# A change to a kernel

A Trainium2 kernel in raw Bass for eight cores. Each change is traced through the code before it is run; then its result is given, and at the end why.

## The inputs

From the reference program:

~~~python
D_MODEL = 1024
BATCH = 8
SEQ = 2048
DEPTH = 1
CHUNK = 128
A_GROUPS = 8
A_GROUP_DIM = D_MODEL // A_GROUPS
A_WIDTH = A_GROUPS * A_GROUP_DIM
B_HEADS = 16
B_HEAD_DIM = D_MODEL // B_HEADS
B_WIDTH = B_HEADS * B_HEAD_DIM
DILATED_PATTERNS = ((128, 1), (512, 4), (2048, 16))
N_BRANCHES = 2
D_FF = 4 * D_MODEL
EPS = 1e-6
IN_SPLITS = (A_WIDTH, 2 * A_WIDTH, 2 * A_WIDTH + B_WIDTH, 2 * A_WIDTH + 2 * B_WIDTH,
             2 * A_WIDTH + 3 * B_WIDTH, 2 * A_WIDTH + 3 * B_WIDTH + D_MODEL)
IN_COLS = 2 * A_WIDTH + 3 * B_WIDTH + N_BRANCHES * D_MODEL
kernel_name = "hybrid_gmlp_dilated_alibi_block"
def setup_inputs(seed: int = 0) -> dict:
    key = jax.random.key(seed)
    ks = jax.random.split(key, 20)
    f32 = jnp.float32
    def nrm(k, shape, scale):
        return jax.random.normal(k, shape, f32) * scale
    def gain(k, n):
        return 1.0 + nrm(k, (DEPTH, n), 0.02)
    return {
        "x": nrm(ks[0], (BATCH, SEQ, D_MODEL), 1.0),
        "norm_mix_pre": gain(ks[1], D_MODEL),
        "w_in": nrm(ks[2], (DEPTH, D_MODEL, IN_COLS), D_MODEL ** -0.5),
        "b_gate": nrm(ks[3], (DEPTH, N_BRANCHES, D_MODEL), 0.02),
        "ln_v_g": gain(ks[4], A_WIDTH),
        "ln_v_b": nrm(ks[5], (DEPTH, A_WIDTH), 0.02),
        "w_s": nrm(ks[6], (DEPTH, A_GROUPS, CHUNK, CHUNK), 0.5 * CHUNK ** -0.5),
        "b_s": 1.0 + nrm(ks[7], (DEPTH, A_GROUPS, CHUNK), 0.02),
        "w_a_proj": nrm(ks[8], (DEPTH, A_WIDTH, D_MODEL), A_WIDTH ** -0.5),
        "w_b_proj": nrm(ks[9], (DEPTH, B_WIDTH, D_MODEL), B_WIDTH ** -0.5),
        "w_out": nrm(ks[10], (DEPTH, D_MODEL, D_MODEL), D_MODEL ** -0.5),
        "norm_mix_post": gain(ks[11], D_MODEL),
        "norm_ffn_pre": gain(ks[12], D_MODEL),
        "w_ff1": nrm(ks[13], (DEPTH, D_MODEL, D_FF), D_MODEL ** -0.5),
        "w_ff2": nrm(ks[14], (DEPTH, D_FF, D_MODEL), D_FF ** -0.5),
        "norm_ffn_post": gain(ks[15], D_MODEL),
    }
~~~

## The kernel

This version passes the check below. Parts that the changes do not touch are left out, as marked.

~~~python
import math
from contextlib import ExitStack
import numpy as np
import ml_dtypes
import concourse.bass as bass
import concourse.mybir as mybir
from concourse.bass_utils import run_bass_kernel_spmd
F32 = mybir.dt.float32
BF16 = mybir.dt.bfloat16
AF = mybir.ActivationFunctionType
ALU = mybir.AluOpType
EPS = 1e-6
SEQ = 2048
DM = 1024
# ... lines 15 to 21 left out
    def wait_ge(self, sem, v):
        if v > self.past.get(id(sem), 0):
            self.e.wait_ge(sem, v)
            self.past[id(sem)] = v
FIRST = ("w6 g0 w16 t0 w4 t1 w4 t2 w4 t3 w6 k0 t4 q0 t5 w4 t6 v0 t7 v1 k1 t8 q1 t9 t10 v2 t11 v3 k2 t12 q2 t13 t14 v4 t15 v5 "
         "k3 q3 v6 v7").split()
FIRST_ACT = "s0 s1 s2 c0 s3 s4 c2 s5 s6 s7 s8 c4 s9 s10 c6 s11 s12 s13 c8 s14 s15 c10 c12 c14".split()
FIRST_DVE = ("x0 x1 x2 c1 x3 x4 c3 x5 x6 k0 x7 K0 q0 c5 x8 x9 v0 c7 v1 x10 x11 k1 x12 q1 c9 x13 v2 c11 x14 v3 x15 k2 c13 K1 q2 "
             "K2 v4 c15 v5 k3 K3 q3 v6 v7").split()
# ... lines 31 to 39 left out
PJ += [("r", n, hf) for n in range(NRAW) for hf in range(2)]
# ... lines 41 to 52 left out
def width(p, blocks):
    if p == 0:
        return 512 if blocks[1] < 15 else 384
    if p == 1:
        return 512 if blocks[1][1] < 3 else 384
# ... lines 58 to 68 stand in the diff
def abank(n):
    return (6, 7) if n % 2 else (4, 5)
GPE = []
for _it in range(28):
    if _it == 0:
# ... lines 74 to 88 stand in the diff
    r = []
    for R in range(g0, 18):
        for g, j in ((R, 0), (R - 2, 5), (R - 1, 3), (R, 1), (R - 2, 6), (R - 1, 4), (R, 2)):
# ... lines 92 to 98 stand in the diff
def prod_order(s, o):
    return [(h, p) for h in range(2) for p in range(4)] if o < 5 + (s == 0) else [(h, p) for p in range(4) for h in range(2)]
# ... lines 101 to 107 stand in the diff
    nc = bass.Bass("TRN2", target_bir_lowering=False)
    def din(name, shape, dt=F32):
        return nc.dram_tensor(name, list(shape), dt, kind="ExternalInput").ap()
    x_d = din("x", [SEQ, DM])
# ... lines 112 to 126 left out
    out_d = nc.dram_tensor("out", [SEQ, DM], F32, kind="ExternalOutput").ap()
    vscr_d = nc.dram_tensor("v_scr", [4, 4, 128, 4, 384], BF16).ap()
    x1_d = nc.dram_tensor("x1_scr", [16, 128, DM], F32).ap()
# ... lines 130 to 146 left out
    def ps(b):
        return psall[:, b, :]
# ... lines 149 to 166 left out
    KT = [buf("KT%d" % i, (120 + 4 * i) * K, [2048]) for i in range(2)]
# ... lines 168 to 216 left out
    hid = buf("hid", 0, [16, 2, 1024])
    TB = buf("TB", 96 * K, [3, 4, 512])
    S1 = buf("S1", 108 * K, [16, 512])
    gfin = buf("gfin", 124 * K, [1024], F32)
# ... lines 221 to 245 left out
    d_c0, d_grow, d_ws, d_bs, d_gain, d_gfin = [sem("d_" + n) for n in ("c0", "grow", "ws", "bs", "gain", "gfin")]
# ... lines 247 to 251 left out
    s_vi, s_pi, s_gn, s_gb, s_sq, s_rs, s_xn, s_tr, s_hta, s_htd = [
# ... lines 253 to 255 left out
    s_hc, s_va, s_ge, s_bn, s_rv, s_nb, s_gc, s_bx, s_u, s_ug, s_gm, s_gt, s_ya = [
# ... lines 257 to 259 left out
    s_o, s_os, s_or, s_op, s_oa, s_oq, s_o2, s_on, s_ot, s_oc = [
        sem("s_" + n) for n in ("o", "os", "or", "op", "oa", "oq", "o2", "on", "ot", "oc")]
    s_f = sems("s_f", 7)
    s_sn1, s_sn2, s_sn3, s_re, s_e0, s_e1, s_e2, s_rl, s_hd, s_ts = [
        sem("s_" + n) for n in ("sn1", "sn2", "sn3", "re", "e0", "e1", "e2", "rl", "hd", "ts")]
    s_w2, s_sb, s_s1, s_ac, s_fs, s_ga, s_fr, s_fi = [sem("s_" + n) for n in ("w2", "sb", "s1", "ac", "fs", "ga", "fr", "fi")]
# ... lines 266 to 275 left out
    def tensor(e):
# ... lines 277 to 292 left out
        def project(G):
            kind, a, b = PJ[G]
            bk = (7, 6)[G % 2]
# ... lines 296 to 318 left out
        def scores(n):
# ... lines 320 to 327 left out
            for i, blk in enumerate(blocks):
                for hh in range(2):
                    rows = slice(64 * hh, 64 * hh + 64)
                    qv = view(QT[d], rows)
                    if p == 0:
                        w = 16 if blk < 15 else 8
                        kk, qq, n0, nn = KT0[d][rows, 128 * blk:128 * blk + 128], qv[:, :, 8 * blk:8 * blk + w], 256 * i, 16 * w
                    elif p == 1:
# ... lines 336 to 338 left out
                        qq, n0, nn = qv[:, 4 * c:4 * c + 4, 32 * m:32 * m + w], 256 * i, 4 * w
                    else:
                        kk, qq, n0, nn = view(KT[d], rows)[:, blk, :], qv[:, blk, :], 128 * i, 128
                    t = mm(psall[:, sb + hh, n0:n0 + nn], kk, qq, i == 0, i == len(blocks) - 1)
            t.then_inc(s_s, 1)
        def pv(hp, c):
# ... lines 345 to 360 left out
            for n2 in range(2):
                s.wait_ge(s_mk, 20 * hp + 8 + 3 * c + n2 + 1)
                for i in range(2):
                    b = 2 * n2 + i
                    w = 64 if b < 3 else 32
                    for hh in range(2):
                        r = PT12[(3 * idx + n2) % NP12][:, hh, 256 * i:256 * i + 4 * w]
# ... lines 368 to 370 left out
            for a in range(4):
                for hh in range(2):
                    m = mm(ps(4 + hh)[:, 128 * a:128 * a + 128], stg[sd][:, 4 * c + a, hj, 64 * hh:64 * hh + 128],
                           PT12[(3 * idx + 2) % NP12][:, hh, 128 * a:128 * a + 128], False, a == 3)
            m.then_inc(s_pt1, 1)
        G = 0
        for t in FIRST:
            n = int(t[1:])
            if t[0] == "w":
                s.wait_ge(s_pi, 1)
                for _ in range(n):
                    mm(ps(2), warm[:, 0:128], warm[:], True, True)
            elif t[0] == "g":
                s.wait_ge(s_vi, 2)
                s.wait_ge(d_grow, 16)
                for hf in range(2):
                    mm(ps(6 + hf), ones1[0:1, :], grow[0:1, 512 * hf:512 * hf + 512], True, True).then_inc(s_gn, 1)
# ... lines 388 to 409 left out
        for t in UPE:
            n = int(t[1:])
            if t[0] == "u":
                g, w = UU[n]
                bk = UBANK[n]
                before = [k for k in range(n) if UBANK[k] == bk]
                if before:
                    s.wait_ge(s_ug, before[-1] + 1)
                elif bk < 4:
                    s.wait_ge(s_ex, 160)
                if bk in (2, 3) and n in (10, 11):
                    s.wait_ge(s_gb, 10)
                if bk in (4, 5):
                    s.wait_ge(s_ge, 2 * 14 + 2)
                s.wait_ge(*((d_wu[g // 2], 32) if g < 4 else (d_wu[2], 64)))
                for kc in range(8):
                    m = mm(ps(bk), wu[g][:, kc, :], hT[:, kc, 512 * w:512 * w + 512], kc == 0, kc == 7)
                m.then_inc(s_u, 1)
            elif t[0] == "a":
# ... lines 429 to 434 left out
                for hf in range(2):
                    if n >= 9:
                        s.wait_ge(s_ge, 2 * (n - 2) + hf + 1)
                    for kc in range(8):
                        m = mm(ps(abank(n)[hf]), hc[:, kc, :], wva[:, kc, 512 * hf:512 * hf + 512], kc == 0, kc == 7)
                    m.then_inc(s_va, 1)
            elif t[0] == "B":
                s.wait_ge(s_vi, 7)
                s.wait_ge(s_pi, 4)
                s.wait_ge(s_ug, 6)
                for hf in range(2):
                    mm(ps(2 + hf), onesf[:], wsTf[:, 512 * hf:512 * hf + 512], True, True).then_inc(s_gn, 1)
            else:
                g, n4 = UORD[n // 4], n % 4
                s.wait_ge(s_gc, 16)
                if n < 2:
                    s.wait_ge(s_ge, 32)
                s.wait_ge(s_gt, n - 1)
                po = ps(6 + n % 2).rearrange("p (t b m) -> p t b m", t=16, b=4)
                for bi in range(4):
                    m = mm(po[:, :, bi, :], gc[:, (4 * n4 + bi + 6) % 16, 128 * g:128 * g + 128], wsT[:, g, :].rearrange("p (t m) -> p t m", t=16),
# ... lines 456 to 458 left out
        rot = [(int(t[1:3]), int(t[4])) for t in GPE if t[0] == "p" and t[1:3] in ("28", "29", "30", "31")]
        def gate_done(it, j):
            s.wait_ge((s_th[0], s_th[1], s_m2, s_m3)[j], it + 1)
        def ffn1(n, j, ba, bb):
            h, g = n // 16, n % 16
            n1, n2 = slice(1024 * h, 1024 * h + 512), slice(1024 * h + 512, 1024 * h + 1024)
            idx = ring_index(h, 1, g)
            wt = r1[ring_slot(idx)]
            first = [i for i in range(idx + 1) if ring_slot(i) == ring_slot(idx)]
            s.wait_ge(d_ra[ring_slot(idx)], 16 * len(first))
            if j >= 2 and j != 5:
                s.wait_ge(d_rb[ring_slot(idx)], 16 * len([i for i in first if i % 30 < 16]))
            bk = (ba, bb, ba, bb, ba, ba, bb)[j]
            if j == 2:
                s.wait_ge(s_sn1, n + 1)
            elif j == 4:
                s.wait_ge(s_sn2, n + 1)
            elif j == 5:
                s.wait_ge(s_sn3, n + 1)
            elif j == 3:
                s.wait_ge(s_e0, n + 1)
            elif j == 6:
                s.wait_ge(s_e1, n + 1)
            if j < 2:
                s.wait_ge(s_oc, 8 * h + 4)
            else:
                s.wait_ge(s_ts, 4 * h + {2: 2, 3: 1, 4: 3, 5: 4, 6: 4}[j])
            for kc in range(4):
# ... lines 487 to 494 stand in the diff
                bk = obank(i)
                before = [k for k in range(i) if obank(k) == bk]
                if before:
                    s.wait_ge(s_oa if before[-1] < NEARLY else s_op, before[-1] + 1)
                elif bk == (4, 5):
                    gate_done(27, 0)
                    gate_done(27, 1)
                elif bk == (6, 7):
                    gate_done(27, 2)
                    gate_done(27, 3)
# ... lines 505 to 513 stand in the diff
            before = [k for k in range(i) if tbank(k) == tbank(i)]
            if before:
                s.wait_ge(s_oc, before[-1] + 1)
            elif tbank(i) == 3:
                gate_done(26, 3)
            else:
                for r in rot[-3:]:
                    gate_done(*r)
            transposes(tbank(i), xn3[0 if i < NEARLY else i % 2]).then_inc(s_ot, 1)
        for t in GPE:
            if t[0] == "p":
                it, j = int(t[1:].split(".")[0]), int(t[-1])
                cb, w = it // 4, it % 4
                if it < 28:
                    bk = 4 * (it % 2) + j
                    if it < 2:
                        used = [k for k in range(32) if UBANK[k] == bk]
                        if used:
                            s.wait_ge(s_ug, used[-1] + 1)
# ... lines 533 to 536 left out
                else:
                    r = rot.index((it, j))
                    bk = r % 3
                    if r >= 3:
                        gate_done(*rot[r - 3])
                    else:
                        gate_done(26, bk)
                s.wait_ge(d_wg[cb % 2], 16 * (cb // 2 + 1))
                if j == 2:
                    s.wait_ge(s_ya, 32)
                elif j == 3:
                    s.wait_ge(s_nm, 64)
                for kc in range(8):
# ... lines 550 to 565 stand in the diff
        A = {"A11": lambda g, c: hid[:, g, 0, c], "A12": lambda g, c: hid[:, g, 1, c],
             "A22": lambda g, c: hid[:, g, 1, 512 + c.start:512 + c.stop],
# ... lines 568 to 588 stand in the diff
                        else:
                            s.wait_ge(s_oc, 16)
                    else:
                        s.wait_ge(*{0: (s_fi, 4), 2: (s_fi, 8), 4: (s_ac, 10), 6: (s_ac, 12)}[ba])
                ffn1(n, j, ba, bb)
            for o, (nm, src, q, bank0, start) in enumerate(PROD):
                for hh, p in prod_order(h, o):
# ... lines 596 to 598 left out
                    bk = bank0 + p
                    if o == 0:
                        s.wait_ge(s_hd, 32 * h + 16 * hh + 16)
                        if hh == 0:
                            last = [g for g in range(g0, 16) if pairs[(g - g0) % 4][0] == p // 2 * 2][-1]
                            s.wait_ge(s_e2 if p % 2 else s_re, 16 * h + last + 1)
# ... lines 605 to 619 left out
                    for g in range(8):
                        m = mm(ps(bk), A[nm](8 * hh + g, slice(128 * p, 128 * p + 128)), (r2[slot])[:, g, :],
                               start and hh == 0 and g == 0, hh == 1 and g == 7)
                    m.then_inc(s_w2, 1)
    def scalar(e):
        s = Stream(e)
        def square(out, src, acc):
            return e.activation(out=out, in_=src, func=AF.Square, accum_out=acc)
        s.wait_ge(s_vi, 1)
        e.activation(out=stat[:, 63:64], in_=stat[:, 62:63], func=AF.Exp)
        for t in FIRST_ACT:
            n = int(t[1:])
            if t[0] == "s":
                s.wait_ge(d_x[n % NX], 16 * (n // NX + 1))
                s.wait_ge(s_sq, n)
                square(junk[:], xt[n % NX][:], stat[:, n:n + 1]).then_inc(s_sq, 1)
            else:
                s.wait_ge(s_tr, n + 1)
                e.activation(out=hT[:, :, 128 * n:128 * n + 128], in_=ps((4, 5, 0, 1)[n % 4]).bitcast(BF16).rearrange("p (k t) -> p k t", k=8),
# ... lines 639 to 670 left out
        for t in UACT:
            n = int(t[1:])
            if t[0] == "u":
                g, w = UU[n]
                s.wait_ge(s_u, n + 1)
                e.activation(out=yaT[:, g, 512 * w:512 * w + 512], in_=ps(UBANK[n]), func=AF.Gelu_apprx_tanh).then_inc(s_ug, 1)
            elif t[0] == "a":
                s.wait_ge(s_gc, n - 2)
                for hf in range(2):
                    hs = slice(512 * hf, 512 * hf + 512)
                    if n < NRAW:
                        s.wait_ge(s_pc, PJI["r", n, hf] + 1)
                        src = raw[n][:, hs]
                    else:
                        s.wait_ge(s_va, 2 * (n - NRAW) + hf + 1)
# ... lines 686 to 692 left out
        def tanh(it, j):
# ... lines 694 to 696 left out
            bk = 4 * (it % 2) + j
            if it >= 28:
                bk = [t for t in GPE if t[0] == "p" and t[1:3] in ("28", "29", "30", "31")].index("p%d.%d" % (it, j)) % 3
            e.activation(out=sg[it % 2][j][:], in_=ps(bk), func=AF.Tanh, scale=0.5,
                         bias=small[:, bg_c + 8 * j + cb:bg_c + 8 * j + cb + 1]).then_inc(s_th[j], 1)
        def snap(dst, bk, sig):
            e.activation(out=dst[:], in_=ps(bk), func=AF.Copy).then_inc(sig, 1)
        def ffn1(n, j, bk):
            h, g = n // 16, n % 16
            s.wait_ge(s_f[j], n + 1)
            if j == 5:
                e.activation(out=hid[:, g, 1, 0:512], in_=ps(bk), func=AF.Relu).then_inc(s_re, 1)
                return
            k = {0: 0, 2: 1, 4: 2}[j]
            users = (s_e0, s_e2, s_e1)
            if n < NMIX:
                q = 3 * g + k
                if q >= 8:
                    s.wait_ge(users[(q - 8) % 3], (q - 8) // 3 + 1)
                dst = sne[q % 8]
            else:
                dst = snap_buf(h, g, k)
                if h == 0 and g == NMIX:
                    s.wait_ge(d_x1[2], 16)
                    s.wait_ge(s_on, 3)
                if (h == 0 and g >= NMIX + 4) or (h == 1 and g >= 4):
                    s.wait_ge(users[k], n - 3)
                elif h == 1:
                    i = (3 * g + k + 8) % 12
                    s.wait_ge(s_fi, 2 * (i - 8) + 2 if i >= 8 else 8 + 2 * (i % 4) + 2)
            snap(dst, bk, (s_sn1, s_sn2, s_sn3)[k])
        def snap_buf(h, g, k):
            return sn[(3 * (g - NMIX) + k) % 12] if h == 0 else sn[(3 * g + k + 8) % 12]
        def square_sum(h, o, p):
            q = 16 * h + 4 * (1, 4, 5, 6).index(o) + p
            s.wait_ge(s_fs, q)
            if o == 5:
                s.wait_ge(s_w2, f2count(h, o, 1, p))
                src = ps(p)
# ... lines 736 to 739 left out
            square(junk4[:], src, st[p][:, col:col + 1]).then_inc(s_fs, 1)
# ... lines 741 to 743 left out
        for t in OACT:
            if t[0] == "h":
                tanh(int(t[1:3]), int(t[-1]))
            elif t[0] in "1234":
                ffn1(int(t[2:]), {"1": 0, "2": 2, "3": 4, "4": 5}[t[0]], 0)
            else:
# ... lines 750 to 761 stand in the diff
                if h == 1 and q == 0:
                    square_sum(0, 6, 3)
            for o in range(7):
                for p in range(4):
                    if o in (0, 3, 4):
                        s.wait_ge(s_w2, f2count(h, o, 1, p))
                        if o == 0:
                            s.wait_ge(s_e2, 16 * h + 16)
# ... lines 770 to 775 left out
    def out_act(s, e, square, kind, i):
        u = st[i % 4]
        early = i < NEARLY
        if kind == "s":
            s.wait_ge(s_o, i + 1)
            s.wait_ge(s_or, 2 * i - 6)
            s.wait_ge(s_os, i)
            b0 = obank(i)[0]
            square(junk5[0 if early else 1][:], psall[:, b0:b0 + 2, :].rearrange("p b c -> p (b c)"), u[:, 0:1]).then_inc(s_os, 1)
        elif kind == "q":
            s.wait_ge(s_oa, i + 1)
            s.wait_ge(s_o2, 2 * i - 6)
            s.wait_ge(s_oq, i)
            square(junk6[0 if early else 1][:], xo[xslot[i]][:], u[:, 5:6]).then_inc(s_oq, 1)
        else:
            s.wait_ge(s_ot, i + 1)
            e.activation(out=h2T[:, :, 128 * i:128 * i + 128], in_=ps(tbank(i)).bitcast(BF16).rearrange("p (k t) -> p k t", k=8),
                         func=AF.Copy).then_inc(s_oc, 1)
    def vector(e):
        s = Stream(e)
        def tt(out, a, b, op):
            return e.tensor_tensor(out=out, in0=a, in1=b, op=op)
        def stt(out, a, sc, b, op0, op1):
            return e.scalar_tensor_tensor(out=out, in0=a, scalar=sc, in1=b, op0=op0, op1=op1)
        e.memset(stat[:], 0.0).then_inc(s_vi, 1)
        e.memset(ones1[0:1, :], 1.0).then_inc(s_vi, 1)
        for i in range(2):
            e.memset(stg[i][:, :, :, 64:128], 1.0).then_inc(s_vi, 1)
        for hf in range(2):
            s.wait_ge(s_gn, hf + 1)
            e.tensor_copy(out=gbc[:, 512 * hf:512 * hf + 512], in_=ps(6 + hf)).then_inc(s_gb, 1)
        s.wait_ge(d_c0, 32)
        e.tensor_scalar(out=small[:, bg_c:bg_c + 16], in0=small[:, bg_c:bg_c + 16], scalar1=0.5, scalar2=1.0, op0=ALU.mult,
                        op1=ALU.mult).then_inc(s_vi, 1)
# ... lines 810 to 822 left out
        def copy_k0(hp, w):
            s.wait_ge(s_pc, PJI["k", hp, w] + 1)
            o0 = KT0[hp % 2][:].rearrange("p (b t m a) -> p t a b m", b=16, t=4, a=4)[:, w]
            k = KT[hp % 2][:, 512 * w:512 * w + 512].rearrange("p (a m) -> p a m", a=4)
            e.tensor_copy(out=o0, in_=k.rearrange("p a (b m) -> p a b m", b=16)).then_inc(s_k0, 1)
        G = 0
        for t in FIRST_DVE:
            n = int(t[1:])
            if t[0] == "x":
# ... lines 832 to 835 left out
                stt(xn[n % NXN][:], xt[n % NX][:], stat[:, 16 + n:17 + n], gbc[:], ALU.mult, ALU.mult).then_inc(s_xn, 1)
            elif t[0] == "c":
                s.wait_ge(s_tr, n + 1)
                e.tensor_copy(out=hT[:, :, 128 * n:128 * n + 128],
                              in_=ps((4, 5, 0, 1)[n % 4]).bitcast(BF16).rearrange("p (k t) -> p k t", k=8)).then_inc(s_htd, 1)
# ... lines 841 to 845 left out
        def mask(n):
# ... lines 847 to 860 left out
            if p == 2:
                f = lambda t: t[:, :, :].rearrange("p h (a q) -> p h a q", a=4)
                tt(f(pt), f(et), eb[:, :, 512:640].unsqueeze(2).broadcast_to([128, 2, 4, 128]), ALU.mult).then_inc(s_mk, 1)
            elif W == 512:
                f = lambda t: t[:, :, :].rearrange("p h (a q) -> p h a q", a=2)
                tt(f(pt), f(et), eb[:, :, 256 * p:256 * p + 256].unsqueeze(2).broadcast_to([128, 2, 2, 256]), ALU.mult).then_inc(s_mk, 1)
            else:
                o0 = 256 * p
# ... lines 869 to 871 left out
                tt(f(pt), f(et), eb[:, :, o0:o0 + 256].rearrange("p h (a q) -> p h a q", a=a)[:, :, :, 0:w], ALU.mult).then_inc(s_mk, 1)
        def norms(idx):
            hp, c = idx // 4, idx % 4
            s.wait_ge(s_rx, idx + 1)
            for hh in range(2):
                lo = 64 * hh
                tt(ybT[lo:lo + 64, hp, 512 * c:512 * c + 512], psr(4 + hh, lo, lo + 64), Lr[idx % 2][lo:lo + 64, :], ALU.mult).then_inc(s_nm, 1)
# ... lines 879 to 910 left out
        def stats(n):
            b = bst[n % 4]
            s.wait_ge(s_gc, n - 3)
            for hf in range(2):
                s.wait_ge(s_ge, 2 * n + hf + 1)
                e.bn_stats(out=b[:, 6 * hf:6 * hf + 6], in_=gv[n % 3][:, 512 * hf:512 * hf + 512]).then_inc(s_bn, 1)
            s.wait_ge(s_bn, 3 * n + 2)
            e.bn_aggr(out=b[:, 12:14], in_=b[:, 0:12]).then_inc(s_bn, 1)
        for t in UDVE:
# ... lines 920 to 922 left out
            elif t[0] == "N":
# ... lines 924 to 926 left out
                stt(b[:, 14:15], b[:, 12:13], -1.0, b[:, 15:16], ALU.mult, ALU.mult).then_inc(s_nb, 1)
            elif t == "W0":
                s.wait_ge(d_ws, 32)
                w = wsTf[:].rearrange("p (g t) -> p g t", g=8)
                tt(w, w, maskt[:].unsqueeze(1).broadcast_to([128, 8, 128]), ALU.mult).then_inc(s_vi, 1)
            elif t == "W1":
                s.wait_ge(s_vi, 6)
                e.tensor_copy(out=wsT[:].rearrange("p g t -> p (g t)"), in_=wsTf[:]).then_inc(s_vi, 1)
            elif t[0] == "B":
                s.wait_ge(d_bs, 16)
                for g in range(8):
                    s.wait_ge(s_gn, 2 + g // 4 + 1)
                    c = slice(128 * g, 128 * g + 128)
                    stt(BS[:, c], ps(2 + g // 4)[:, 128 * (g % 4):128 * (g % 4) + 128], small[:, lb_c + g:lb_c + g + 1], BS[:, c], ALU.mult,
                        ALU.add).then_inc(s_gb, 1)
# ... lines 942 to 949 left out
        for m0 in range(0, 32, 2):
            for m in (m0, m0 + 1):
# ... lines 952 to 955 left out
                stt(tmpm[m % 2][:], ps(6 + m % 2), small[:, lg_c + g:lg_c + g + 1], Rx[:, g, :], ALU.mult, ALU.add).then_inc(s_gt, 1)
            for m in (m0, m0 + 1):
                g, n4 = UORD[m // 4], m % 4
                s.wait_ge(s_ug, 4 * (m // 4) + 4)
                s.wait_ge(s_gt, m + 1)
                y = yv[:, g, :, 32 * n4:32 * n4 + 32]
                tt(y, y, tmpm[m % 2][:].rearrange("p (t q) -> p t q", t=16), ALU.mult).then_inc(s_ya, 1)
        rot = [(int(t[1:3]), int(t[4])) for t in GPE if t[0] == "p" and t[1:3] in ("28", "29", "30", "31")]
        def merge(it):
            cb, w = it // 4, it % 4
            bk = [4 * (it % 2) + j if it < 28 else rot.index((it, j)) % 3 for j in range(4)]
# ... lines 967 to 969 left out
            stt(g[1][:], g[1][:], 1.0, ps(bk[3]), ALU.add, ALU.mult).then_inc(s_m3, 1)
# ... lines 971 to 973 left out
            stt(m[:], g[0][:], 1.0, ps(bk[2]), ALU.add, ALU.mult).then_inc(s_m2, 1)
            s.wait_ge(s_m3, it + 1)
            s.wait_ge(s_m2, it + 1)
            tt(merged[:, cb, 512 * w:512 * w + 512], m[:], g[1][:], ALU.add).then_inc(s_mg, 1)
        def weight_sums(n):
# ... lines 979 to 983 left out
            ops = ((4, 0, 3, ALU.add), (5, 4, 1, ALU.subtract), (6, 1, 0, ALU.subtract), (7, 2, 5, ALU.subtract)) if n < 16 else (
                (4, 0, 1, ALU.subtract), (5, 3, 4, ALU.subtract), (6, 3, 0, ALU.subtract), (7, 2, 5, ALU.subtract))
            for q in (0, 2, 1, 3):
# ... lines 987 to 991 left out
                tt(b[:, o, :], b[:, a, :], b[:, c, :], op).then_inc(s_cb, 1)
        def ffn1(n, k, bk):
            h, g = n // 16, n % 16
            if n < NMIX:
                a = [sne[(3 * g + j) % 8] for j in range(3)]
            elif h == 0:
                a = [sn[(3 * (g - NMIX) + j) % 12] for j in range(3)]
            else:
                a = [sn[(3 * g + j + 8) % 12] for j in range(3)]
            if k == 0:
                if n == 8:
                    s.wait_ge(s_ot, 16)
                    s.wait_ge(s_oq, 16)
                    for i in range(7):
                        s.wait_ge(d_x1[i], 16 * xslot.count(i))
                if n == 0:
                    s.wait_ge(s_gp[1], 32)
                s.wait_ge(s_f[1], n + 1)
                s.wait_ge(s_sn1, n + 1)
                tt(hid[:, g, 0, 0:512], ps(bk), a[0][:], ALU.add).then_inc(s_e0, 1)
            elif k == 1:
                s.wait_ge(s_f[3], n + 1)
                s.wait_ge(s_sn3, n + 1)
                tt(hid[:, g, 1, 512:1024], ps(bk), a[2][:], ALU.add).then_inc(s_e1, 1)
# ... lines 1016 to 1032 stand in the diff
            n1, n2 = slice(1024 * h, 1024 * h + 512), slice(1024 * h + 512, 1024 * h + 1024)
            s.wait_ge(s_oc, 8 * h + 8)
            if h:
                s.wait_ge(s_f[2], 16)
                s.wait_ge(s_f[3], 16)
                s.wait_ge(s_f[5], 16)
# ... lines 1039 to 1041 left out
            if k == 0:
                m = tt(TB[:, 0], h2T[:, 0:4, n2], h2T[:, 0:4, n1], ALU.subtract)
            elif k == 1:
                m = tt(TB[:, 1], h2T[:, 4:8, n2], TB[:, 0], ALU.subtract)
            elif k == 2:
                m = tt(h2T[:, 0:4, n2], h2T[:, 4:8, n2], h2T[:, 0:4, n2], ALU.subtract)
            else:
                m = tt(TB[:, 2], h2T[:, 4:8, n1], TB[:, 1], ALU.subtract)
            m.then_inc(s_ts, 1)
        def out_row(kind, i):
            u, x_ = st[i % 4], xo[xslot[i]]
            b0 = obank(i)[0]
            pp = psall[:, b0:b0 + 2, :].rearrange("p b c -> p (b c)")
            if kind == "p":
                s.wait_ge(s_or, 2 * i + 2)
                s.wait_ge(d_gain, 32)
                if i < NEARLY:
                    m = stt(pp, pp, u[:, 4:5], gpost[:], ALU.mult, ALU.mult)
                else:
                    s.wait_ge(s_oa, i - 1)
                    if i == NEARLY:
                        s.wait_ge(s_gp[3], 32)
                    m = stt(tp[i % 2][:], pp, u[:, 4:5], gpost[:], ALU.mult, ALU.mult)
                m.then_inc(s_op, 1)
            elif kind == "a":
                s.wait_ge(s_op, i + 1)
                s.wait_ge(d_x[xslot[i]], 32 + 16 * xslot[:i + 1].count(xslot[i]))
                tt(x_[:], pp if i < NEARLY else tp[i % 2][:], x_[:], ALU.add).then_inc(s_oa, 1)
            else:
                s.wait_ge(s_o2, 2 * i + 2)
                s.wait_ge(d_gain, 32)
                s.wait_ge(s_oa, i + 1)
                b = 0 if i < NEARLY else i % 2
                before = [k for k in range(i) if (0 if k < NEARLY else k % 2) == b]
                if before:
                    s.wait_ge(s_ot, before[-1] + 1)
                stt(xn3[b][:], x_[:], u[:, 7:8], gpre[:], ALU.mult, ALU.mult).then_inc(s_on, 1)
# ... lines 1079 to 1082 left out
        for t in ODVE:
            if t[0] == "b":
                weight_sums(int(t[1:]))
            elif t[0] == "m":
                merge(int(t[1:]))
# ... lines 1088 to 1102 stand in the diff
            s.wait_ge(s_w2, f2count(h, o, 1, p))
            s.wait_ge(s_sb, 12 * h + (0, 8, 4)[q] + p + 1)
            tt(d[:], ps(4 + p), d[:], ALU.add).then_inc(s_ac, 1)
        def gained(h, o, p):
            q = (1, 4, 5, 6).index(o)
            hf = 1 if o in (4, 6) else 0
            src = ps(p) if o == 5 else sn[(0, 8, 0, 4)[q] + p][:]
            s.wait_ge(s_fs, 16 * h + 4 * q + p + 1)
            s.wait_ge(s_vi, 8)
            tt(src, src, gfin[:, 512 * hf:512 * hf + 512], ALU.mult).then_inc(s_ga, 1)
        def fin(h, o, p):
            u = (h, o, p)
            c0 = 12 if o == 5 else 8
# ... lines 1116 to 1118 left out
            for hf in range(2):
                src = (ps(p), sn[8 + p][:])[hf] if o == 5 else (sn[p][:], sn[4 + p][:])[hf]
                x_ = xi_half(u, hf)
                stt(x_, src, st[p][:, c0 + 3:c0 + 4], x_, ALU.mult, ALU.add).then_inc(s_fi, 1)
        def end_half(h):
            fin(h, 6, 2)
            gained(h, 6, 3)
# ... lines 1126 to 1132 stand in the diff
                if q == 0:
                    s.wait_ge(s_hd, 32 * h + 8 * g4 + 8)
                    if h:
                        s.wait_ge(s_w2, 40)
                    tt(S1[:, gs, :], hid[:, gs, 0, 512:1024], hid[:, gs, 1, 512:1024], ALU.add).then_inc(s_s1, 1)
                else:
                    s.wait_ge(s_s1, w0 + 2 * g4 + 1)
                    tt(hid[:, gs, 0, 512:1024], hid[:, gs, 0, 0:512], hid[:, gs, 0, 512:1024], ALU.subtract).then_inc(s_s1, 1)
            for q, (g, j) in enumerate(rounds(g0)):
                n, bb = 16 * h + g, pairs[(g - g0) % 4][1]
# ... lines 1143 to 1157 stand in the diff
                    gained(h, 1, p - 1)
            gained(h, 1, 3)
            for hh in range(2):
                for p in range(4):
# ... lines 1162 to 1164 left out
                    tt(S1[:, gs, c], S1[:, gs, c], hid[:, gs, 0, c], ALU.subtract).then_inc(s_s1, 1)
                    s.wait_ge(s_s1, q + 1)
                    s.wait_ge(s_w2, f2count(h, 1, hh, p))
                    tt(hid[:, gs, 1, c], hid[:, gs, 1, c], S1[:, gs, c], ALU.subtract).then_inc(s_s1, 1)
# ... lines 1169 to 1189 left out
    def gpsimd(e):
        s = Stream(e)
        def rstd(src, mid, dst, sc, eps, half, sig, count):
            e.tensor_scalar(out=mid, in0=src, scalar1=sc, scalar2=eps, op0=ALU.mult, op1=ALU.add).then_inc(sig, 1)
# ... lines 1194 to 1321 left out
        for t in OACT:
            i = int(t[1:]) if t[0] in "sq" else 0
            u = st[i % 4]
            if t[0] == "s":
                s.wait_ge(s_os, i + 1)
                s.wait_ge(s_op, i - 3)
# ... lines 1328 to 1335 left out
        def factor(h, o, p):
            u, c0, q = st[p], 12 if o == 5 else 8, 16 * h + 8 * (o == 6) + 2 * p
            s.wait_ge(s_fs, 16 * h + 4 * (o - 3) + p + 1)
            e.tensor_scalar(out=u[:, c0 + 2:c0 + 3], in0=u[:, c0:c0 + 1], scalar1=u[:, c0 + 1:c0 + 2], scalar2=DM * EPS, op0=ALU.add,
                            op1=ALU.add).then_inc(s_fr, 1)
            s.wait_ge(s_fr, q + 1)
            e.tensor_tensor(out=u[:, c0 + 3:c0 + 4], in0=u[:, c0 + 2:c0 + 3], in1=nhalf[:, 0:1], op=ALU.pow).then_inc(s_fr, 1)
# ... lines 1343 to 1354 left out
    def sync(e):
# ... lines 1356 to 1365 left out
        def load_v(hp):
# ... lines 1367 to 1369 left out
            s0 = src.rearrange("(c b q) x -> c q b x", c=4, q=32)
# ... lines 1371 to 1438 left out
        def load_xo(i):
            j = xslot[i]
            before = [k for k in range(i) if xslot[k] == j]
            if before:
                s.wait_ge(d_x1[j], 16 * len(before))
                s.wait_ge(s_on, before[-1] + 1)
                s.wait_ge(s_oq, before[-1] + 1)
            elif j >= 3:
                s.wait_ge(s_gp[3], 32)
            elif j == 2:
                s.wait_ge(s_gp[2], 28)
            else:
                stored(22)
            load(xo[j][:], toks(x_d, i), d_x[j])
# ... lines 1453 to 1455 left out
        def ring_wait(idx):
            slot = ring_slot(idx)
            before = [i for i in range(idx) if ring_slot(i) == slot]
            if before:
                b = before[-1]
                h, r = b // 30, b % 30
                if r < 16:
                    s.wait_ge(s_f[6], 16 * h + r + 1)
# ... lines 1464 to 1471 left out
            else:
                s.wait_ge(s_op, 16)
                s.wait_ge(s_on, 16)
        def load_w1(h, g):
            idx = ring_index(h, 1, g)
            ring_wait(idx)
            stored(g)
            wt = r1[ring_slot(idx)]
            load(wt[:, 0:3].rearrange("p q k c -> p (q k c)"), w1b_d[g][:, 512:2048], d_ra[ring_slot(idx)])
            load(wt[:, 3:7].rearrange("p q k c -> p (q k c)"), w1c_d[g], d_rb[ring_slot(idx)])
# ... lines 1482 to 1490 left out
        def load_xi(h, o, p):
# ... lines 1492 to 1498 left out
            else:
                for j in range(7):
                    s.wait_ge(s_f[j], 16 * (XI[u] // 4) + 16)
# ... lines 1502 to 1506 left out
        for n in range(32):
# ... lines 1508 to 1514 left out
            if n == 23:
                load_xo(0)
                load_xo(1)
# ... lines 1518 to 1520 left out
            if n == 27:
                load_xo(2)
            if n == 28:
                store_x1(0)
            if n == 29:
                store_x1(1)
                load_xo(3)
                load_xo(4)
                load_xo(5)
                load_xo(6)
                s.wait_ge(s_gp[2], 32)
                load(gfin[:], gains_d[3:4, :].partition_broadcast(128), d_gfin)
                load_w1(0, 0)
                store_x1(2)
# ... lines 1535 to 1564 stand in the diff
                load_w2(0, o, hh)
                if (o, hh) in ((2, 0), (2, 1)):
                    for p in (2 * hh, 2 * hh + 1):
                        load_xi(0, 5, p)
        load_w1(1, 0)
        load_w1(1, 1)
        load_xi(0, 6, 2)
        load_xi(0, 6, 3)
        load_w1(1, 2)
        load_w1(1, 3)
        load_w1(1, 4)
        for p in range(4):
            load_xi(1, 5, p)
        for g in range(5, 16):
            load_w1(1, g)
# ... lines 1580 to 1585 left out
        for o in (5, 6):
            for p in range(4):
                u = (1, o, p)
                for hf in range(2):
                    s.wait_ge(s_fi, 16 + 8 * (o == 6) + 2 * p + hf + 1)
                    e.dma_start(out=toks(out_d, xi_row(u))[:, 512 * hf:512 * hf + 512], in_=xi_half(u, hf)).then_inc(d_xi[XI[u]], 16)
# ... lines 1592 to 1608 left out
def _consts():
# ... lines 1610 to 1615 left out
    q0 = (16 * m16 + (t // 4) + 4 * (t % 4)).reshape(-1)
# ... lines 1617 to 1620 left out
    q1 = (4 * m64 + a).reshape(-1)
# ... lines 1622 to 1677 left out
~~~

## The check

Each version is built for the chip and then run in the instruction-level simulator with its race detector on. The run must end, and the outputs must be finite and agree with the reference within bounds. A version can fail by a data race, a semaphore race, a deadlock, NaN or inf, wrong values, a read of memory that it has not written, or a refusal by the build. The simulator fills memory that was never written with NaN and refuses most reads of bytes that still belong to an earlier tile.

## Change 1, to the kernel above

~~~diff
--- before.py
+++ after.py
@@ -58,11 +58,11 @@
     return 512
 UORD = (0, 2, 1, 3, 4, 5, 6, 7)
 UU = [(g, w) for g in UORD for w in range(4)]
-UPE = ("u0 u1 u2 u3 a7 a8 u4 a9 u5 a10 u6 a11 u7 a12 B0 a13 u8 a14 u9 a15 u10 u11 u12 u13 u14 u15 "
+UPE = ("u0 u1 u2 u3 u4 u5 a7 u6 u7 a8 u8 u9 a9 u10 u11 a10 a11 a12 B0 a13 a14 a15 u12 u13 u14 u15 "
        "m0 m1 u16 m2 m3 u17 m4 m5 u18 m6 m7 u19 m8 m9 u20 m10 m11 u21 m12 m13 u22 m14 m15 u23 m16 m17 u24 m18 m19 u25 m20 m21 "
        "u26 m22 m23 u27 m24 m25 u28 m26 m27 u29 m28 m29 u30 m30 m31 u31").split()
-UACT = ("a0 a1 u0 u1 a2 i0 u2 u3 a3 i1 a4 i2 a5 i3 a6 i4 a7 u4 i5 a8 i6 u5 a9 i7 u6 a10 i8 u7 a11 i9 a12 i10 u8 a13 i11 u9 a14 "
-        "i12 a15 i13 u10 u11 i14 u12 u13 i15").split() + ["u%d" % k for k in range(14, 32)]
+UACT = ("a0 a1 u0 a2 u1 i0 u2 a3 i1 u3 a4 i2 u4 a5 i3 u5 a6 i4 u6 i5 a7 u7 i6 a8 u8 i7 u9 a9 i8 u10 a10 i9 u11 a11 i10 a12 i11 a13 "
+        "i12 a14 i13 a15 i14 u12 u13 i15").split() + ["u%d" % k for k in range(14, 32)]
 UDVE = ("S0 S1 W0 N0 S2 W1 N1 S3 N2 S4 N3 S5 N4 S6 N5 S7 N6 S8 N7 S9 N8 S10 N9 S11 N10 S12 N11 B0 S13 N12 X0 X1 S14 N13 X2 X3 S15 "
         "N14 X4 X5 N15 X6 X7").split()
 UBANK = [(2, 3, 0, 1)[k % 4] for k in range(8)] + [0, 1, 2, 3] + [(4, 5, 0, 1, 2, 3)[k % 6] for k in range(20)]
@@ -74,15 +74,25 @@
         GPE += ["p0.0", "p0.1", "p0.3", "p1.0", "p1.1", "p0.2", "p1.3", "p1.2"]
     elif _it > 1:
         GPE += ["p%d.%d" % (_it, j) for j in (0, 1, 3, 2)]
-GPE += ("p28.0 p28.1 p28.3 p28.2 p29.0 p29.1 o0 p29.3 p29.2 o1 p30.0 p30.1 p30.3 t0 p30.2 o2 p31.0 p31.1 t1 p31.3 p31.2 o3 "
-        "o4a t2 o4b o5 o6a t3 o6b o7a t4 o7b o8a f0.0 f0.1 o8b o9a t5 o9b t6 o10 t7 o11 t8 f0.3 o12a f0.2 o12b t9 f0.4 o13a f0.5 o13b f0.6 "
-        "f1.0 t10 o14a f1.1 f1.2 o14b t11 f1.4 f1.3 f1.5 o15a f1.6 f2.0 t12 o15b f2.1 f2.2 t13 f2.3 f2.4 f2.5 f2.6").split()
-OACT = ("s0 q0 s1 h30.0 h30.1 c0 q1 s2 h31.0 h31.1 c1 q2 s3 c2 s4 q3 s5 q4 s6 c3 s7 c4 q5 1.0 q6 s8 c5 q7 c6 s9 q8 s10 c7 q9 s11 c8 2.0 s12 "
-        "c9 q10 3.0 4.0 s13 q11 1.1 c10 2.1 q12 s14 c11 3.1 4.1 q13 s15 1.2 c12 2.2 q14 c13 3.2 4.2").split()
-ODVE = ("p0 a0 n0 b29 p1 m30 a1 n1 p2 b30 m31 a2 n2 p3 a3 p4 a4 n3 b31 p5 n4 a5 p6 a6 n5 p7 a7 n6 e0.0 p8 a8 n7 p9 a9 n8 T0 p10 n9 T1 T2 T3 a10 p11 "
-        "e1.0 a11 p12 n10 e2.0 a12 e0.1 n11 p13 e1.1 a13 n12 e2.1 p14 e0.2 a14 n13 p15 e1.2 a15 n14 e2.2").split()
+GPE += ("p28.0 p28.1 p28.3 p28.2 p29.0 p29.1 o0 p29.3 p29.2 o1 p30.0 p30.1 p30.3 p30.2 t0 o2 p31.0 p31.1 p31.3 p31.2 t1 o3 "
+        "o4 t2 o5 t3 o6 t4 o7 t5 o8 t6 o9 t7 o10 t8").split()
+OACT = ("s0 q0 s1 h30.0 h30.1 q1 c0 s2 h31.0 h31.1 c1 q2 s3 s4 q3 c2 s5 q4 c3 s6 q5 c4 s7 q6 c5 s8 q7 c6 s9 q8 c7 s10 q9 c8").split()
+ODVE = ("p0 a0 b29 n0 p1 a1 m30 n1 b30 p2 m31 a2 n2 p3 a3 b31 p4 n3 a4 p5 n4 a5 p6 n5 a6 p7 n6 a7 p8 n7 a8 p9 n8 a9 T0 T1 p10 T2 T3 "
+        "n9 a10").split()
+NMIX = 5
+for _k in range(NMIX):
+    GPE += (("f%d.0 f%d.1 o%d:0 o%d:1 " + ("t9 " if _k == 0 else "") + "f%d.2 f%d.3 o%d:2 f%d.4 o%d:3 t%d f%d.5 f%d.6")
+            % (_k, _k, 11 + _k, 11 + _k, _k, _k, 11 + _k, _k, 11 + _k, 10 + _k, _k, _k)).split()
+    OACT += ["1.%d" % _k, "q%d" % (10 + _k)] + (["c9"] if _k == 0 else []) + ["2.%d" % _k, "3.%d" % _k, "s%d" % (11 + _k), "4.%d" % _k, "c%d" % (10 + _k)]
+    ODVE += (["e2.%d" % (_k - 1), "p%d" % (10 + _k), "a%d" % (10 + _k)] if _k else []) + ["e0.%d" % _k] + (["e3.%d" % (_k - 1)] if _k else []) + [
+        "n%d" % (10 + _k), "e1.%d" % _k]
+ODVE += ["e2.4", "p15", "a15", "e3.4"]
 def obank(i):
-    return (0, 1) if i == 5 else ((4, 5), (6, 7))[(i + (i > 5)) % 2]
+    if i < 4:
+        return ((4, 5), (6, 7))[i % 2]
+    if i < 11:
+        return ((4, 5), (0, 1), (6, 7))[(i - 4) % 3]
+    return ((4, 5), (6, 7))[i % 2]
 def tbank(i):
     return 3 if i <= 4 else 2 + i % 2
 def rounds(g0):
@@ -92,7 +102,6 @@
             if g0 <= g < 16:
                 r.append((g, j))
     return r
-NMIX = 3
 WSTEP = (0, 1, 4, 3, 5, 2, 6)
 PROD = (("A11", "b", 1, 0, True), ("A12", "b", 2, 4, True), ("S", "c", 0, 4, True), ("S", "c", 1, 0, False), ("S3", "c", 2, 0, False),
         ("A22", "c", 3, 0, False), ("A12", "b", 3, 4, False))
@@ -101,7 +110,7 @@
 def f2count(s, o, h, p):
     return 56 * s + 8 * o + prod_order(s, o).index((h, p)) + 1
 def ring_slot(idx):
-    return idx if idx < 3 else (3, 0, 4, 1, 2)[(idx - 3) % 5]
+    return idx if idx < 4 else (0, 1, 2, 4, 3)[(idx - 4) % 5]
 def ring_index(s, kind, n):
     return 30 * s + n if kind == 1 else 30 * s + 16 + n
 def build_nc():
@@ -487,8 +496,9 @@
                 r = (h2T[:, kc, n1], h2T[:, 4 + kc, n1], TB[:, 1, kc, :], TB[:, 0, kc, :], h2T[:, kc, n2], TB[:, 2, kc, :], h2T[:, 4 + kc, n2])[j]
                 m = mm(ps(bk), wt[:, WSTEP[j], kc, :], r, j in (0, 1, 3) and kc == 0, kc == 3)
             m.then_inc(s_f[j], 1)
-        def out_proj(i, hf):
-            if hf == 0:
+        def out_proj(i, q):
+            hf = q // 2
+            if q == 0:
                 if i == 0:
                     s.wait_ge(d_wo, 64)
                 s.wait_ge(s_mg, 28 + i // 4 + 1)
@@ -505,9 +515,9 @@
                 else:
                     for r in rot[-3:]:
                         gate_done(*r)
-            for kc in range(8):
+            for kc in range(4 * (q % 2), 4 * (q % 2) + 4):
                 m = mm(ps(obank(i)[hf]), merged[:, kc, 128 * i:128 * i + 128], wout[:, kc, 512 * hf:512 * hf + 512], kc == 0, kc == 7)
-            if hf:
+            if q == 3:
                 m.then_inc(s_o, 1)
         def out_transpose(i):
             s.wait_ge(s_on, i + 1)
@@ -550,16 +560,16 @@
                     m = mm(ps(bk), wg[cb % 2][:, j, kc, :], srcs[j][:, kc, 512 * w:512 * w + 512], kc == 0, kc == 7)
                 m.then_inc(s_gp[j], 1)
             elif t[0] == "o":
-                i = int(t[1:].rstrip("ab"))
-                for hf in ((0, 1) if t[-1] not in "ab" else (0,) if t[-1] == "a" else (1,)):
-                    out_proj(i, hf)
+                i = int(t[1:].split(":")[0])
+                for q in (int(t[-1]),) if ":" in t else range(4):
+                    out_proj(i, q)
             elif t[0] == "t":
                 out_transpose(int(t[1:]))
             else:
                 n, j = int(t[1:].split(".")[0]), int(t[-1])
                 if j < 2:
                     if n == 0:
-                        s.wait_ge(s_op, 6)
+                        s.wait_ge(s_op, 9)
                     else:
                         s.wait_ge(s_re if j == 0 else s_e2, n)
                 ffn1(n, j, 0, 1)
@@ -568,21 +578,19 @@
              "S3": lambda g, c: hid[:, g, 0, 512 + c.start:512 + c.stop], "S": lambda g, c: S1[:, g, c]}
         for h in range(2):
             g0 = NMIX if h == 0 else 0
-            pairs = ((6, 7), (4, 5), (0, 1), (2, 3)) if h == 0 else ((0, 1), (2, 3), (4, 5), (6, 7))
+            pairs = ((4, 5), (6, 7), (0, 1), (2, 3)) if h == 0 else ((0, 1), (2, 3), (4, 5), (6, 7))
             for q, (g, j) in enumerate(rounds(g0)):
                 n = 16 * h + g
                 ba, bb = pairs[(g - g0) % 4]
-                if h == 0 and q == 4:
-                    out_transpose(14)
-                if h == 0 and q == 10:
+                if h == 0 and q == 7:
                     out_transpose(15)
                 if j < 2:
                     if g - g0 >= 4:
                         s.wait_ge(s_re if j == 0 else s_e2, n - 3)
                     elif h == 0:
-                        if ba == 6:
+                        if ba == 4:
                             s.wait_ge(s_op, 15)
-                        elif ba == 4:
+                        elif ba == 6:
                             s.wait_ge(s_op, 16)
                         elif ba == 0:
                             s.wait_ge(s_re if j == 0 else s_e2, NMIX)
@@ -750,12 +758,11 @@
                 out_act(s, e, square, t[0], int(t[1:]))
         for h in range(2):
             g0 = NMIX if h == 0 else 0
-            pairs = ((6, 7), (4, 5), (0, 1), (2, 3)) if h == 0 else ((0, 1), (2, 3), (4, 5), (6, 7))
+            pairs = ((4, 5), (6, 7), (0, 1), (2, 3)) if h == 0 else ((0, 1), (2, 3), (4, 5), (6, 7))
             for q, (g, j) in enumerate(rounds(g0)):
-                if h == 0 and q == 4:
-                    out_act(s, e, square, "c", 14)
+                if h == 0 and q == 2:
                     out_act(s, e, square, "q", 15)
-                if h == 0 and q == 10:
+                if h == 0 and q == 8:
                     out_act(s, e, square, "c", 15)
                 if j in (0, 2, 4, 5):
                     ffn1(16 * h + g, j, pairs[(g - g0) % 4][0])
@@ -1016,17 +1023,17 @@
                 s.wait_ge(s_e1, n + 1)
                 e.tensor_scalar(out=hid[:, g, 1, 512:1024], in0=hid[:, g, 1, 512:1024], scalar1=0.0, scalar2=0.0, op0=ALU.max,
                                 op1=ALU.max).then_inc(s_rl, 1)
-            elif k == 3:
+            elif k == 2:
+                s.wait_ge(s_f[6], n + 1)
+                s.wait_ge(s_sn2, n + 1)
+                tt(hid[:, g, 0, 512:1024], ps(bk), a[1][:], ALU.add).then_inc(s_e2, 1)
+            else:
+                s.wait_ge(s_e0, n + 1)
+                s.wait_ge(s_e2, n + 1)
+                e.tensor_scalar(out=hid[:, g, 0, :], in0=hid[:, g, 0, :], scalar1=0.0, scalar2=0.0, op0=ALU.max, op1=ALU.max).then_inc(s_rl, 1)
                 s.wait_ge(s_re, n + 1)
                 s.wait_ge(s_rl, 2 * n + 1)
                 tt(hid[:, g, 1, :], hid[:, g, 1, :], hid[:, g, 1, :], ALU.mult).then_inc(s_hd, 1)
-            else:
-                s.wait_ge(s_f[6], n + 1)
-                s.wait_ge(s_sn2, n + 1)
-                tt(hid[:, g, 0, 512:1024], ps(bk), a[1][:], ALU.add).then_inc(s_e2, 1)
-                s.wait_ge(s_e0, n + 1)
-                s.wait_ge(s_e2, n + 1)
-                e.tensor_scalar(out=hid[:, g, 0, :], in0=hid[:, g, 0, :], scalar1=0.0, scalar2=0.0, op0=ALU.max, op1=ALU.max).then_inc(s_rl, 1)
                 s.wait_ge(s_rl, 2 * n + 2)
                 tt(hid[:, g, 0, :], hid[:, g, 0, :], hid[:, g, 0, :], ALU.mult).then_inc(s_hd, 1)
         def token_sums(h, k):
@@ -1088,15 +1095,9 @@
             elif t[0] == "T":
                 token_sums(0, int(t[1:]))
             elif t[0] == "e":
-                k, n = int(t[1]), int(t[3:])
-                if k == 2:
-                    ffn1(n, 3, 1)
-                ffn1(n, k, 1)
+                ffn1(int(t[3:]), int(t[1]), 1)
             else:
                 out_row(t[0], int(t[1:]))
-        out_row("n", 15)
-        s.wait_ge(d_gfin, 16)
-        e.tensor_scalar(out=gfin[:], in0=gfin[:], scalar1=math.sqrt(DM), scalar2=0.0, op0=ALU.mult, op1=ALU.add).then_inc(s_vi, 1)
         def acc(h, o, p):
             q = (1, 4, 6).index(o)
             d = sn[(0, 8, 4)[q] + p]
@@ -1126,7 +1127,7 @@
             fin(h, 6, 3)
         for h in range(2):
             g0 = NMIX if h == 0 else 0
-            pairs = ((6, 7), (4, 5), (0, 1), (2, 3)) if h == 0 else ((0, 1), (2, 3), (4, 5), (6, 7))
+            pairs = ((4, 5), (6, 7), (0, 1), (2, 3)) if h == 0 else ((0, 1), (2, 3), (4, 5), (6, 7))
             w0 = 24 * h
             def s1_sum(q, g4):
                 gs = slice(4 * g4, 4 * g4 + 4)
@@ -1143,15 +1144,21 @@
                 if j == 1:
                     ffn1(n, 0, bb)
                 elif j == 6:
+                    ffn1(n, 2, bb)
                     ffn1(n, 3, bb)
-                    ffn1(n, 2, bb)
-                    if g % 4 == 3:
-                        s1_sum(0, g // 4)
-                        s1_sum(1, g // 4)
                 elif j == 4:
                     ffn1(n, 1, bb)
+                    if g > 4 and g % 4 in (1, 2):
+                        s1_sum(g % 4 - 1, g // 4 - 1)
+                if h == 0 and (g, j) == (NMIX, 1):
+                    out_row("n", 15)
+                if h == 0 and (g, j) == (NMIX + 1, 6):
+                    s.wait_ge(d_gfin, 16)
+                    e.tensor_scalar(out=gfin[:], in0=gfin[:], scalar1=math.sqrt(DM), scalar2=0.0, op0=ALU.mult, op1=ALU.add).then_inc(s_vi, 1)
                 if h == 1 and (g, j) == (0, 1):
                     end_half(0)
+            s1_sum(0, 3)
+            s1_sum(1, 3)
             for p in range(4):
                 acc(h, 1, p)
                 if p:
@@ -1535,30 +1542,17 @@
                 load_xo(7)
                 load_xo(8)
                 store_x1(3)
-        load_w1(0, 1)
         for i in range(4, 16):
             store_x1(i)
-            if i == 4:
-                load_xo(9)
-            elif i == 5:
-                load_xo(10)
-            elif i == 6:
-                load_xo(11)
-                load_w1(0, 2)
-            elif i == 7:
-                load_xo(12)
-            elif i == 8:
-                load_xo(13)
-            elif i == 9:
-                load_xo(14)
-                load_w1(0, 3)
-            elif i == 10:
-                load_xo(15)
-            elif i == 12:
-                load_w1(0, 4)
+            if i < 11:
+                load_xo(i + 5)
+            if i in (4, 6, 8):
+                load_w1(0, i // 2 - 1)
+            elif i >= 11 and i < 15:
+                load_w1(0, i - 7)
         load_xi(0, 6, 0)
         load_xi(0, 6, 1)
-        for g in range(5, 16):
+        for g in range(8, 16):
             load_w1(0, g)
         for o in range(7):
             for hh in range(2):
~~~

### Trace

1. The hunks, in order.
- `UPE`/`UACT`: reorders the gelu projections `u`, value blocks `a` and token `B0` on TensorE, and `a`/`u`/`i` on ScalarE; banks 0-7, `s_u`, `s_ug`, `s_va`, `s_gn`, `s_gb`. `UDVE` and `UBANK` stay.
- `GPE`/`OACT`/`ODVE`, `NMIX` 3 to 5, `obank`: new out-projection and ffn1 interleave; banks 0,1,4-7.
- `ring_slot`: slots of `r1`/`r2`, and so the waits on `d_ra`, `d_rb`.
- `out_proj` in quarters; `f0` waits `s_op` 9.
- `pairs` for h = 0; places of t15, q15, c15.
- DVE `ffn1` k = 2 and 3 regrouped; `s_rl`, `s_hd`, `s_e2`.
- `ODVE` dispatch, n15 and the `gfin` scale moved into the rounds, `s1_sum` moved.
- Sync: order of `load_xo`, `load_w1`, `store_x1`.

2. `UPE`, banks. `UBANK` gives u0..u7 banks 2,3,0,1,2,3,0,1, then u8..u11 banks 0,1,2,3, then u12 bank 4 and u13 bank 5.
- First trips: u4 (bank 2) waits `s_ug` 1 and u5 (bank 3) waits `s_ug` 2.
- `UACT` starts `a0 a1 u0 a2 u1`, so both arrive.
- u8 waits `s_ug` 7 (u6) and u9 waits 8 (u7); `UACT` reaches u6 and u7 before a8 and u8.
- a9 waits `s_ge` 15 and 16, from a7; `UACT` has a7 before u7.
These close.

3. `UPE`, token u10. Its bank is 2, and the previous user u4 asks `s_ug` 5, which arrives. The code then has:
`if bk in (2, 3) and n in (10, 11): s.wait_ge(s_gb, 10)`.
Who brings `s_gb` to 10? The `gbc` copies add 2 (`for hf in range(2)` ... `.then_inc(s_gb, 1)`). The DVE token `B0` adds 8, one per g, reading `ps(2 + g // 4)`. So 10 means that all eight reads of banks 2 and 3 by DVE `B0` are done.

4. What does DVE `B0` wait for? `s.wait_ge(s_gn, 2 + g // 4 + 1)`: 3 for g = 0..3 and 4 for g = 4..7. `s_gn` gets 2 from the `g0` token in `FIRST`. The third and fourth come from the TensorE `B` token:
`mm(ps(2 + hf), onesf[:], wsTf[...], True, True).then_inc(s_gn, 1)`.
Where is that token now? The new `UPE` reads `... u8 u9 a9 u10 u11 a10 a11 a12 B0 a13 ...`, so `B0` stands after u10. The old list had `... a12 B0 a13 u8 a14 u9 a15 u10 ...`, before it.

5. Can the stream pass u10 some other way?
- The wait is a TensorE instruction in that engine's own stream, ahead of u10's matmuls. The Trainium skill's architecture page gives each engine its own instruction stream, synchronised with others only through semaphores. The reorder window its TensorE page describes pulls only LDWEIGHTS ahead; matmuls stay in program order. Nothing lets `B0`'s matmuls pass u10.
- `Stream.wait_ge` omits a wait for a positive value only if this stream already waited for at least that value. No earlier printed TensorE wait on `s_gb` is for 10, and one would stall in the same way.
- Could hidden code raise `s_gb`? The printed increments already sum to exactly 10, the constant that worked with `B0` ahead of u10. The left-out lines did not change, and two printed sites make the whole count.
So TensorE at u10 waits for DVE `B0`, DVE waits for `s_gn` 3, and that increment is behind u10 on TensorE. The cycle holds on every schedule.

6. The state when it stops. TensorE has issued u0..u9 and a7..a9. ScalarE then lacks `s_u` 11 at its u10. DVE has at most reached `B0` in `UDVE`, with `s_gn` at 2 and `s_gb` at 2.

7. Had it run on, `B0` would also be wrong in its own wait: `s.wait_ge(s_ug, 6)` covers u4 and u5 as the last users of banks 2 and 3, but u10 and u11 now come before it, whose gelus give `s_ug` 11 and 12. That is a possible PSUM hazard behind the cycle, and it is never reached.

8. `GPE` and `obank`. Tokens o0..o15, t0..t14 and their p/a/n/s/q/c partners appear once each; q15, c15, t15 and n15 are in the rounds. o5 (banks 0,1) waits on `rot[-3:]`, whose banks are 1, 2, 0. o8 follows o5. `f0.0` waits `s_op` 9, and t8 before it needs n8, which waits `s_oa` 9, so even an in-place `a8` read of banks 0,1 is finished. o11 (6,7) follows o9, and o15 follows o13. Closed.

9. The mixed block, k = 0. f0.2 needs `1.0`, f0.3 needs `e0.0`, f0.4 needs `2.0`, t10 needs n10 after `e0.0` and q10, and f0.5 needs `3.0`. ScalarE has `1.0 q10 c9 2.0 3.0 s11 4.0 c10`, in step with it. For k = 4 the `sne` index q = 12 waits `s_e2` 2, from e2.1. Closed.

10. `s_rl` goes e1.n, e3.n, e1.(n+1), e3.(n+1) in both the mix and the rounds, so the values 2n+1 and 2n+2 keep their meaning; the VectorE queue is strict FIFO by the TensorE page. `s1_sum(0, 0)` at (5,4) needs `s_hd` 8, given by e3.3. Closed on the printed lines.

11. `pairs`, h = 0: g5 waits `s_op` 15 (o14 in 4,5), g6 waits 16 (o15 in 6,7), g7 waits `s_re`/`s_e2` 5, g8 waits `s_oc` 16. t15 at q = 7 follows n15 at (5,1). Closed.

12. `ring_slot`: idx 4, 5, 6 reuse slots 0, 1, 2 after f0.6, f1.6, f2.6; idx 7 takes slot 4 first. The first-use waits per slot are in left-out lines, so whether slot 3 can be loaded in time for f3 is not settled here.

13. Weighing: the u10/`B0` cycle in steps 3 to 5 is certain and lies in the earlier phase. The bank hazard of step 7 and the unsettled slot wait come after it. The forecast is that the version stops with TensorE and VectorE waiting on each other.

Verdict before the run: it deadlocks (chance of passing: 2 in 100).

### Result

The version deadlocked.

~~~text
DeadlockException: Deadlock detected!
simulate(): machine quiescent with 5 timeline(s) still parked — deadlock:
  Core 0: PL waits for PE, PE waits for DVE, DVE waits for PL.
  Core 0: PL is stuck at I-13759 (EventSemaphore, just before kernel.py:1221): s_va (Sem198) is 6 and must be >= 8. PE I-4566 (Matmult, kernel.py:288) would add 1, but comes 26 instructions after I-4540, where PE is stuck; 11 more instructions would add to it.
  Core 0: PE is stuck at I-4540 (EventSemaphore, just before kernel.py:288): s_gb (Sem178) is 2 and must be >= 10. DVE I-11592 (TensorScalarPtr, kernel.py:806) would add 1, but comes 40 instructions after I-11552, where DVE is stuck; 7 more instructions would add to it.
  Core 0: DVE is stuck at I-11552 (EventSemaphore, just before kernel.py:806): s_rv (Sem201) is 14 and must be >= 16. PL I-13762 (TensorScalarPtr, kernel.py:1200) would add 1, but comes 3 instructions after I-13759, where PL is stuck; 17 more instructions would add to it.
  Core 0: SP is stuck at I-14209 (EventSemaphore, just before kernel.py:1365): s_ya (Sem209) is 0 and must be >= 32. DVE I-11654 (TensorTensor, kernel.py:804) would add 1, but comes 102 instructions after I-11552, where DVE is stuck; 31 more instructions would add to it.
  Core 0: ACT is stuck at I-9594 (EventSemaphore, just before kernel.py:699): s_nb (Sem202) is 7 and must be >= 8. DVE I-11553 (TensorScalarPtr, kernel.py:806) would add 1, but comes 1 instruction after I-11552, where DVE is stuck; 8 more instructions would add to it.
~~~

## Trying a fix

Steps 3 to 5 found it: PE I-4540 is u10, s_gb 2 of 10. DVE stops earlier, at s_rv 14 of 16; PL needs s_va 8, from a10, also behind u10. Moving B0 alone leaves S12 needing a12, so u10/u11 move on both engines.

~~~diff
--- before.py
+++ after.py
@@ -59,9 +59,9 @@
 UORD = (0, 2, 1, 3, 4, 5, 6, 7)
 UU = [(g, w) for g in UORD for w in range(4)]
-UPE = ("u0 u1 u2 u3 u4 u5 a7 u6 u7 a8 u8 u9 a9 u10 u11 a10 a11 a12 B0 a13 a14 a15 u12 u13 u14 u15 "
+UPE = ("u0 u1 u2 u3 u4 u5 a7 u6 u7 a8 u8 u9 a9 a10 a11 a12 B0 a13 a14 a15 u10 u11 u12 u13 u14 u15 "
        "m0 m1 u16 m2 m3 u17 m4 m5 u18 m6 m7 u19 m8 m9 u20 m10 m11 u21 m12 m13 u22 m14 m15 u23 m16 m17 u24 m18 m19 u25 m20 m21 "
        "u26 m22 m23 u27 m24 m25 u28 m26 m27 u29 m28 m29 u30 m30 m31 u31").split()
-UACT = ("a0 a1 u0 a2 u1 i0 u2 a3 i1 u3 a4 i2 u4 a5 i3 u5 a6 i4 u6 i5 a7 u7 i6 a8 u8 i7 u9 a9 i8 u10 a10 i9 u11 a11 i10 a12 i11 a13 "
-        "i12 a14 i13 a15 i14 u12 u13 i15").split() + ["u%d" % k for k in range(14, 32)]
+UACT = ("a0 a1 u0 a2 u1 i0 u2 a3 i1 u3 a4 i2 u4 a5 i3 u5 a6 i4 u6 i5 a7 u7 i6 a8 u8 i7 u9 a9 i8 a10 i9 a11 i10 a12 i11 a13 "
+        "i12 a14 i13 a15 u10 u11 i14 u12 u13 i15").split() + ["u%d" % k for k in range(14, 32)]
 UDVE = ("S0 S1 W0 N0 S2 W1 N1 S3 N2 S4 N3 S5 N4 S6 N5 S7 N6 S8 N7 S9 N8 S10 N9 S11 N10 S12 N11 B0 S13 N12 X0 X1 S14 N13 X2 X3 S15 "
         "N14 X4 X5 N15 X6 X7").split()
~~~

After a9 TensorE reaches a10, which needs only a8's gelu, and frees the Pool wait. a11 to a15 need gelus that precede u10 on ScalarE, B0 again follows u5 as last user of banks 2 and 3, and DVE B0 can bring s_gb to 10 before u10. The rest of the change remains exposed: the left-out ring and slot waits, and the new out-projection and ffn1 interleave, may hide a second fault. A pass is somewhat more likely than not. Chance of passing: 62 in 100.

The patched version passed the check.

The pass confirms that the deadlock is gone in the simulator; the patched version was not run on a chip. It is a cure by order: u10 and u11 follow `B0` and a15 on TensorE and a15 on ScalarE, as they did before the change; the rest of the change stays. Neither list's edit was tested alone. "needs only a8's gelu" goes too far: that is a10's printed `s_ge` wait, and lines 429 to 434 are left out. The wait at `n in (10, 11)` still depends on this token order.

## Why change 1 failed

A wait must not precede, in its own engine's stream, what its fulfilment depends on, through however many other engines. The rule comes from the code and the message. The architecture page of the Trainium skill has each engine run its own stream, synchronised only by semaphores, so a chip would hang too (not run). Before the change, a10 to a12 and `B0` all stood ahead of u10 in `UPE`, and u10 and u11 followed a15 in `UACT`.

The trace in hindsight. Steps 3 to 5 decided it: the cycle they find through TensorE's `B0` stands in the printed lines, and the message has PE stuck at u10's wait.

Step 5, "DVE waits for `s_gn` 3", is false for the stop: DVE is parked earlier, at N7. Step 6, "ScalarE then lacks `s_u` 11 at its u10", is false: ScalarE is parked at i7, before u9. Step 13, "TensorE and VectorE waiting on each other", omits Pool.

The Pool wait is in left-out lines, but the `B0` cycle needs none of them. Step 7's possible hazard stands for bank 3 on the printed lines: a12 waits for a10's gelu, which follows u10's gelu on ScalarE but precedes u11's, so only bank 2 is covered. In the patched version u10 and u11 follow `B0`, so `s_ug` 6 again covers the last users of banks 2 and 3. Step 12's open slot wait did not stop the patched version in the simulator.

To carry over. When an engine's token list is reordered, check each wait keyed to a fixed index or count, such as `n in (10, 11)` or `s_ug` 6, against the new places of the tokens that fulfil it, on every engine in the chain, and of the bank users that it must now cover.
